# A change to a kernel

A Trainium2 kernel in Tile. Each change is traced through the code before it is run; then its result is given, and at the end why.

## The inputs

From the reference program:

~~~python
D_MODEL = 1024
BATCH = 1
SEQ = 1024
DEPTH = 2
A_HEADS = 4
A_KEY_DIM = 128
A_VAL_DIM = 128
A_KEY_WIDTH = A_HEADS * A_KEY_DIM
A_WIDTH = A_HEADS * A_VAL_DIM
HGRN_CHUNK = 64
B_WIDTH = D_MODEL - A_WIDTH
B_BLOCKS = 8
B_BLOCK_DIM = B_WIDTH // B_BLOCKS
B_CONV = 4
RG_C = 8.0
C_HEADS = 16
C_HEAD_DIM = D_MODEL // C_HEADS
Q_BLOCK = 128
D_FF = 2816
FFN_CONV = 3
EPS = 1e-6
N_EVEN = (DEPTH + 1) // 2
N_ODD = DEPTH // 2
EVEN_SIZES = (A_KEY_WIDTH, A_KEY_WIDTH, A_WIDTH, A_WIDTH, B_WIDTH, B_WIDTH)
EVEN_IN = sum(EVEN_SIZES)
ODD_SIZES = (D_MODEL, D_MODEL, D_MODEL, C_HEADS)
ODD_IN = sum(ODD_SIZES)
kernel_name = 'hybrid_hgrn2_rglru_fox_convffn'
_drawn_inputs = setup_inputs
def setup_inputs(seed: int = 0) -> dict:
    key = jax.random.key(seed)
    ks = jax.random.split(key, 20)
    f32 = jnp.float32
    nrm = jax.random.normal
    a0 = jax.random.uniform(ks[11], (N_EVEN, B_WIDTH), f32, 0.9 ** (1.0 / RG_C), 0.999 ** (1.0 / RG_C))
    return {
        'x': nrm(ks[0], (BATCH, SEQ, D_MODEL), f32),
        'norm_gains': 1.0 + 0.1 * nrm(ks[1], (DEPTH, 4, D_MODEL), f32),
        'even_w_in': nrm(ks[2], (N_EVEN, D_MODEL, EVEN_IN), f32) * D_MODEL ** -0.5,
        'hgrn_lb_logits': 0.1 * nrm(ks[3], (DEPTH + 1, A_KEY_WIDTH), f32),
        'hgrn_norm': 1.0 + 0.1 * nrm(ks[4], (N_EVEN, A_WIDTH), f32),
        'rg_conv_w': nrm(ks[5], (N_EVEN, B_CONV, B_WIDTH), f32) * B_CONV ** -0.5,
        'rg_conv_b': 0.01 * nrm(ks[6], (N_EVEN, B_WIDTH), f32),
        'rg_wa': nrm(ks[7], (N_EVEN, B_BLOCKS, B_BLOCK_DIM, B_BLOCK_DIM), f32) * B_BLOCK_DIM ** -0.5,
        'rg_ba': 0.01 * nrm(ks[8], (N_EVEN, B_WIDTH), f32),
        'rg_wx': nrm(ks[9], (N_EVEN, B_BLOCKS, B_BLOCK_DIM, B_BLOCK_DIM), f32) * B_BLOCK_DIM ** -0.5,
        'rg_bx': 0.01 * nrm(ks[10], (N_EVEN, B_WIDTH), f32),
        'rg_lambda': jnp.log(a0) - jnp.log1p(-a0),
        'even_w_out': nrm(ks[12], (N_EVEN, A_WIDTH + B_WIDTH, D_MODEL), f32) * (A_WIDTH + B_WIDTH) ** -0.5,
        'odd_w_in': nrm(ks[13], (N_ODD, D_MODEL, ODD_IN), f32) * D_MODEL ** -0.5,
        'fox_f_bias': jax.random.uniform(ks[14], (N_ODD, C_HEADS), f32, 1.0, 5.0),
        'odd_w_out': nrm(ks[15], (N_ODD, D_MODEL, D_MODEL), f32) * D_MODEL ** -0.5,
        'ffn_w_up': nrm(ks[16], (DEPTH, D_MODEL, 2 * D_FF), f32) * D_MODEL ** -0.5,
        'ffn_conv_w': nrm(ks[17], (DEPTH, FFN_CONV, 2 * D_FF), f32) * FFN_CONV ** -0.5,
        'ffn_conv_b': 0.01 * nrm(ks[18], (DEPTH, 2 * D_FF), f32),
        'ffn_w_down': nrm(ks[19], (DEPTH, D_FF, D_MODEL), f32) * D_FF ** -0.5,
    }
def setup_inputs(seed=0):
    import zlib
    import numpy as np
    out = dict(_drawn_inputs(seed))
    spreads = {}
    factors = {'hgrn_lb_logits': 8.0, 'rg_ba': 34.946, 'rg_bx': 25.755, 'ffn_conv_b': 4.76}
    for name, (base, spread) in spreads.items():
        noise = np.random.default_rng([zlib.crc32(name.encode()), seed]).standard_normal(out[name].shape)
        drawn = base * np.exp(spread * noise) if base else spread * noise
        out[name] = __import__('jax').numpy.asarray(drawn.astype(out[name].dtype))
    for name, factor in factors.items():
        out[name] = (out[name] * factor).astype(out[name].dtype)
    return out
~~~

## The kernel

This version passes the check below. Parts that the changes do not touch are left out, as marked.

~~~python
from contextlib import ExitStack
import concourse.bass as bass
import concourse.tile as tile
from concourse import mybir
from concourse.masks import make_identity
from concourse._compat import with_exitstack
F32 = mybir.dt.float32
F32R = mybir.dt.float32r
I32 = mybir.dt.int32
U8 = mybir.dt.uint8
AF = mybir.ActivationFunctionType
ALU = mybir.AluOpType
AX = mybir.AxisListType
PSUM = bass.MemoryType.PSUM
DRAM = bass.MemoryType.DRAM
P = 128
D = 1024
T = 1024
KT = D // P
HT = 512
NH = T // HT
# ... lines 22 to 39 left out
    rg_bx: bass.AP,
    rg_lambda: bass.AP,
    even_w_out: bass.AP,
    odd_w_in: bass.AP,
    fox_f_bias: bass.AP,
    odd_w_out: bass.AP,
    ffn_w_up: bass.AP,
    ffn_conv_w: bass.AP,
    ffn_conv_b: bass.AP,
    ffn_w_down: bass.AP,
    out: bass.AP,
):
    nc = tc.nc
    act, dve, pe, pool = nc.scalar, nc.vector, nc.tensor, nc.gpsimd
    const = ctx.enter_context(tc.tile_pool(name="const", bufs=1))
    dram = ctx.enter_context(tc.tile_pool(name="dram", bufs=1, space=DRAM))
    hpool = ctx.enter_context(tc.tile_pool(name="hpool", bufs=4))
    rawp = ctx.enter_context(tc.tile_pool(name="rawp", bufs=3))
# ... lines 58 to 65 stand in the diff
        return psp.tile([P, 4, P], F32, tag="tr", name="tr")
    def scoped(name, bufs, space=None):
        kw = {} if space is None else {"space": space}
        return tc.tile_pool(name=name, bufs=bufs, reuse_waits="tile", **kw)
    x_rows = [x[0, t * P : (t + 1) * P, :] for t in range(8)]
    out_rows = [out[0, t * P : (t + 1) * P, :] for t in range(8)]
    mids = [
        [dram.tile([P, D], F32, tag=f"mid{i}_{t}", name=f"mid{i}_{t}") for t in range(8)]
        for i in range(3)
    ]
    ident = const.tile([P, P], F32, name="ident")
    make_identity(nc, ident)
    def rsqrt(v, n, tagp):
        y = small.tile([P, n], F32, tag=f"ry{n}", name=f"ry_{tagp}")
        c = small.tile([P, n], F32, tag=f"rc{n}", name=f"rc_{tagp}")
        dve.tensor_scalar(
            out=y.bitcast(I32), in0=v.bitcast(I32), scalar1=-0.5, scalar2=float(0x5F3759DF),
            op0=ALU.mult, op1=ALU.add,
        )
        for _ in range(3):
            dve.tensor_tensor(out=c, in0=y, in1=y, op=ALU.mult)
            dve.scalar_tensor_tensor(out=c, in0=c, scalar=-0.5, in1=v, op0=ALU.mult, op1=ALU.mult)
            dve.scalar_tensor_tensor(out=y, in0=c, scalar=1.5, in1=y, op0=ALU.add, op1=ALU.mult)
        return y
    def log1p_into(o, e, tmp, tmp2):
        dve.tensor_scalar(out=tmp, in0=e, scalar1=2.0, scalar2=None, op0=ALU.add)
        dve.reciprocal(out=tmp, in_=tmp)
        dve.tensor_tensor(out=tmp, in0=tmp, in1=e, op=ALU.mult)
        dve.tensor_tensor(out=tmp2, in0=tmp, in1=tmp, op=ALU.mult)
        dve.tensor_scalar(out=o, in0=tmp2, scalar1=1.0 / 15.0, scalar2=None, op0=ALU.mult)
# ... lines 96 to 109 stand in the diff
        dve.tensor_tensor(out=lo, in0=src, in1=hi.bitcast(F32), op=ALU.subtract)
    def mm3(o, wh, wl, xh, xl, start, stop):
# ... lines 112 to 125 stand in the diff
            for i in range(NH)
        ]
    def gain_bcast(pl, l, i, which):
        g = pl.tile([P, D], F32, tag=which, name=f"gain{l}{i}")
        nc.gpsimd.dma_start(out=g, in_=norm_gains[l, i].partition_broadcast(P))
        return g
    def moments(n, parts):
        ss = small.tile([P, n], F32, tag=f"m{n}", name="ss")
        srcs = parts if isinstance(parts, list) else [parts]
        if len(srcs) == 2:
            dve.tensor_tensor(out=ss, in0=srcs[0], in1=srcs[1], op=ALU.add)
            dve.tensor_scalar(out=ss, in0=ss, scalar1=1.0 / D, scalar2=EPS, op0=ALU.mult, op1=ALU.add)
        else:
            dve.tensor_scalar(out=ss, in0=srcs[0], scalar1=1.0 / D, scalar2=EPS, op0=ALU.mult, op1=ALU.add)
        return rsqrt(ss, n, "m")
    def pre_norm(ts, xts, g, h, slot):
        n = len(ts)
        ss = small.tile([P, n], F32, tag=f"ss{n}", name="ss")
        hts = []
        for i in range(n):
            ht = slot("ht")
            act.activation(out=ht, in_=xts[i], func=AF.Square, accum_out=ss[:, i : i + 1])
            hts.append(ht)
        rs = moments(n, ss)
        for i, t in enumerate(ts):
# ... lines 151 to 154 left out
            hh, hl = h[t // 4]
            c0 = (t % 4) * P
            for q in range(2):
                tp = tr()
                for k in range(4):
                    pe.transpose(tp[:, k, :], ht[:, (4 * q + k) * P : (4 * q + k + 1) * P], ident)
                split(hh[:, 4 * q : 4 * q + 4, c0 : c0 + P], hl[:, 4 * q : 4 * q + 4, c0 : c0 + P], tp)
    def tok_proj(half, tiles, wsrc, xsrc, gpost, dst, np_, ps, slot, tail, group):
        nk = len(tiles)
        y0 = []
        ss0 = small.tile([P, 4], F32, tag="ss0", name="ss0")
        ss1 = small.tile([P, 4], F32, tag="ss1", name="ss1")
        for nh in range(2):
            acc = [ps.tile([P, HT], F32, tag="dn", name="dn", bufs=4) for _ in range(4)]
            for k in range(nk):
                w = load_split(wsrc(k, nh), 1)
                at = tiles[k]
                for tt in range(4):
                    ah = at[:, 0, tt * P : (tt + 1) * P]
                    al = at[:, 1, tt * P : (tt + 1) * P]
                    mm3(acc[tt], ah, al, w[:, 0, 0], w[:, 1, 0], k == 0, k == nk - 1)
            if nh == 0:
                for tt in range(4):
                    y = np_.tile([P, HT], F32, tag="y0", name="y0", bufs=4)
                    act.activation(out=y, in_=acc[tt], func=AF.Square, accum_out=ss0[:, tt : tt + 1])
                    dve.tensor_tensor(out=y, in0=acc[tt], in1=gpost[:, :HT], op=ALU.mult)
                    y0.append(y)
                continue
            for t0 in range(0, 4, group):
                tts = range(t0, t0 + group)
                y1s, xts = [], []
                for tt in tts:
                    y1 = slot("y1")
                    act.activation(out=y1[:, HT:], in_=acc[tt], func=AF.Square, accum_out=ss1[:, tt : tt + 1])
                    y1s.append(y1)
                rs = moments(group, [ss0[:, t0 : t0 + group], ss1[:, t0 : t0 + group]])
                for i, tt in enumerate(tts):
# ... lines 192 to 195 left out
                    dve.tensor_tensor(out=y1[:, HT:], in0=acc[tt], in1=gpost[:, HT:], op=ALU.mult)
                    for cs, src in ((slice(0, HT), y0[tt]), (slice(HT, D), y1[:, HT:])):
                        dve.scalar_tensor_tensor(
                            out=y1[:, cs], in0=src, scalar=r, in1=xt[:, cs], op0=ALU.mult, op1=ALU.add
                        )
                    nc.sync.dma_start(out=dst[t], in_=y1)
                    xts.append(y1)
# ... lines 203 to 205 left out
    def ffn(l, h, xsrc, dst, hn):
        with scoped(f"f{l}", 1) as fp, scoped(f"fps{l}", 1, PSUM) as ps:
            gpost = gain_bcast(fp, l, 3, "gpost")
            slot = lambda nm: fp.tile([P, D], F32, tag="act", name=nm, bufs=FT + 2)
# ... lines 210 to 212 left out
            for half in range(NH):
                acts = []
                for f in range(FT):
                    conv = []
                    for s in range(2):
                        c = s * FT + f
                        wt = load_cols(ffn_w_up[l], c * P)
                        u = pj()
                        proj_cols(u, wt, h, half)
                        y = fp.tile([P, HT], F32, tag=f"cv{s}", name=f"cv{s}", bufs=2 - s)
                        act.activation(
                            out=y, in_=u, func=AF.Identity, scale=cw[:, 2, c : c + 1], bias=cw[:, 3, c : c + 1]
                        )
                        for d in (1, 2):
                            wcol = cw[:, 2 - d, c : c + 1]
                            dve.scalar_tensor_tensor(
                                out=y[:, d:], in0=u[:, : HT - d], scalar=wcol, in1=y[:, d:],
                                op0=ALU.mult, op1=ALU.add,
                            )
                            if half:
                                dve.scalar_tensor_tensor(
                                    out=y[:, :d], in0=halo[:, c, 2 - d :], scalar=wcol, in1=y[:, :d],
                                    op0=ALU.mult, op1=ALU.add,
                                )
                        if not half:
                            dve.tensor_copy(halo[:, c, :], u[:, HT - 2 :])
                        conv.append(y)
# ... lines 240 to 242 left out
                    a = fp.tile([P, 2, HT], F32R, tag="act", name="act", bufs=FT + 2)
                    split(a[:, 0], a[:, 1], gt)
                    acts.append(a)
                tok_proj(
                    half, acts,
                    lambda k, nh: ffn_w_down[l, k * P : (k + 1) * P, nh * HT : (nh + 1) * HT].unsqueeze(1),
                    xsrc, gpost, dst, fp, ps, slot, tail, 2,
# ... lines 250 to 256 left out
    fb = const.tile([16, 1], F32, name="fb")
    h = new_h()
    with scoped("i0", 2) as ip:
        g = ip.tile([P, D], F32, tag="gpre", name="g00", bufs=1)
        nc.gpsimd.dma_start(out=g, in_=norm_gains[0, 0].partition_broadcast(P))
        for t0 in range(0, 8, 2):
            xts = []
            for t in (t0, t0 + 1):
                xt = ip.tile([P, D], F32, tag="xt", name="xt", bufs=8)
                nc.sync.dma_start(out=xt, in_=x_rows[t])
                xts.append(xt)
            pre_norm([t0, t0 + 1], xts, g, h, lambda nm: ip.tile([P, D], F32, tag="ht", name=nm, bufs=4))
# ... lines 269 to 283 left out
        tv = pj()[:, :P]
        pe.transpose(tv, vt, ident)
# ... lines 286 to 312 left out
        dve.reciprocal(out=mx, in_=mx)
# ... lines 314 to 332 left out
    with scoped("mix0", 1) as mp:
# ... lines 334 to 337 left out
        with scoped("t0", 1) as tp, scoped("ps0", 1, PSUM) as ps:
# ... lines 339 to 356 left out
            def block_diag(c):
                ws = []
# ... lines 359 to 369 left out
            def hgrn(hd):
                wf = load_cols(w_in, 512 + hd * P)
                keep = []
                lb_c, lbm_c = lb1[:, hd : hd + 1], lbm[:, hd : hd + 1]
                for half in range(NH):
# ... lines 375 to 385 left out
                    k1 = tmp("k1", 2)
# ... lines 387 to 400 left out
                wq = load_cols(w_in, hd * P)
# ... lines 402 to 410 left out
                wv = load_cols(w_in, 1024 + hd * P)
                vs = []
                for half in range(NH):
                    o = pj()
                    proj_cols(o, wv, h, half)
                    vT = tmp("s", 4)
# ... lines 417 to 421 left out
                    act.copy(v, t)
                    vs.append(v)
                wg = load_cols(w_in, 1536 + hd * P)
                sgs = []
                for half in range(NH):
                    o = pj()
                    proj_cols(o, wg, h, half)
                    sg = tmp("sg", 2)
                    act.activation(out=sg, in_=o, func=AF.Sigmoid)
                    sgs.append(sg)
                prev = None
                for half in range(NH):
                    fg, k1, kt = keep[half]
                    q, v, sg = qd[half], vs[half], sgs[half]
                    st = tr()
                    for i in range(4):
                        cs = slice(i * P, (i + 1) * P)
                        pe.matmul(st[:, i, :], k1[:, cs], q[:, cs], start=True, stop=True)
                    sc = scz
                    dve.copy_predicated(sc, mask, st)
                    states = []
                    ups = [ps.tile([P, 4, P], F32, tag="u", name="u", bufs=2) for _ in range(2)]
                    for n in range(8):
                        r0 = 64 * (n % 2)
                        pe.matmul(
                            ups[n % 2][:, n // 2, :], kt[r0 : r0 + 64, n // 2, :], v[r0 : r0 + 64, n // 2, :],
                            start=True, stop=True,
                        )
                    for n in range(8):
                        states.append(prev)
                        s = tp.tile([P, P], F32, tag="S", name="S", bufs=9)
                        u = ups[n % 2][:, n // 2, :]
                        if prev is None:
                            dve.tensor_copy(s, u)
                        else:
                            dve.scalar_tensor_tensor(
                                out=s, in0=prev, scalar=fg[:, 64 * n + 63 : 64 * n + 64], in1=u,
                                op0=ALU.mult, op1=ALU.add,
                            )
                        prev = s
                    om = ps.tile([P, 4, P], F32, tag="o", name="o", bufs=1)
                    for i in range(4):
                        pe.matmul(om[:, i, :], sc[:, i, :], v[:, i, :], start=True, stop=False, skip_group_check=True)
                        for e2 in range(2):
                            s = states[2 * i + e2]
                            if s is None:
                                continue
                            c0 = i * P + 64 * e2
                            pe.matmul(
                                om[64 * e2 : 64 * e2 + 64, i, :], q[:, c0 : c0 + 64], s,
                                start=False, stop=(e2 == 1), skip_group_check=True,
# ... lines 473 to 475 left out
                    ss = small.tile([P, 4], F32, tag="ss4", name="ss4")
                    dve.tensor_reduce(out=ss, in_=on, axis=AX.X, op=ALU.add)
                    dve.tensor_scalar(out=ss, in0=ss, scalar1=1.0 / P, scalar2=EPS, op0=ALU.mult, op1=ALU.add)
# ... lines 479 to 482 left out
                    oT = tr()
                    for i in range(4):
                        pe.transpose(oT[:, i, :], on[:, i, :], ident)
                    dve.scalar_tensor_tensor(
                        out=sg, in0=oT.rearrange("p a b -> p (a b)"), scalar=hg[:, hd : hd + 1], in1=sg,
# ... lines 488 to 490 left out
                    split(m[:, 0], m[:, 1], sg)
            rh = tp.tile([P, 4, 3], F32, tag="rh", name="rh")
            hs = {}
            def rg_x(c):
                wx = load_cols(w_in, 2048 + c * P)
                cc = slice(c, c + 1)
                bd = block_diag(c)
                prev = None
                for half in range(NH):
                    o = pj()
                    proj_cols(o, wx, h, half)
                    xf = tmp("xf")
                    act.activation(out=xf, in_=o, func=AF.Identity, scale=cvw[:, 3, cc], bias=cvb[:, cc])
                    for d in (1, 2, 3):
                        wcol = cvw[:, 3 - d, cc]
                        dve.scalar_tensor_tensor(
                            out=xf[:, d:], in0=o[:, : HT - d], scalar=wcol, in1=xf[:, d:],
                            op0=ALU.mult, op1=ALU.add,
                        )
                        if half:
                            dve.scalar_tensor_tensor(
                                out=xf[:, :d], in0=rh[:, c, 3 - d :], scalar=wcol, in1=xf[:, :d],
                                op0=ALU.mult, op1=ALU.add,
                            )
                    if not half:
                        dve.tensor_copy(rh[:, c, :], o[:, HT - 3 :])
                    gates = []
                    for nm, w, bias in (("a", bd[0], rba), ("x", bd[1], rbx)):
                        gp = ps.tile([P, HT], F32, tag="g", name="g", bufs=1)
                        pe.matmul(gp, w, xf, start=True, stop=True)
                        gt = tmp(f"g{nm}")
                        act.activation(out=gt, in_=gp, func=AF.Sigmoid, bias=bias[:, cc])
                        gates.append(gt)
# ... lines 524 to 526 left out
                    act.activation(out=a, in_=ra, func=AF.Exp, scale=sp8n[:, cc])
# ... lines 528 to 530 left out
                    dve.scalar_tensor_tensor(out=w, in0=w, scalar=1.0, in1=ra, op0=ALU.add, op1=ALU.mult)
                    act.activation(out=w, in_=w, func=AF.Sqrt)
                    dve.tensor_tensor(out=w, in0=w, in1=ix, op=ALU.mult)
                    hh = tmp("hs", 3)
                    dve.tensor_tensor_scan(
                        hh, a, w, 0.0 if prev is None else prev[:, HT - 1 : HT], ALU.mult, ALU.add
                    )
                    prev = hh
                    hs[c, half] = hh
            def rg_y(c):
                wy = load_cols(w_in, 2560 + c * P)
                for half in range(NH):
                    o = pj()
                    proj_cols(o, wy, h, half)
                    gy = tmp("s", 4)
                    act.activation(out=gy, in_=o, func=AF.Gelu_apprx_tanh)
                    hh = hs.pop((c, half))
                    dve.tensor_tensor(out=gy, in0=gy, in1=hh, op=ALU.mult)
                    m = mix[4 + c][half]
                    split(m[:, 0], m[:, 1], gy)
# ... lines 551 to 562 left out
        h2 = new_h()
        with scoped("n0", 1) as np_, scoped("psn0", 1, PSUM) as ps:
            gpost = gain_bcast(np_, 0, 1, "gpost")
            slot = lambda nm: np_.tile([P, D], F32, tag="sl", name=nm, bufs=8)
            ps_t = tail_to(h2, gain_bcast(np_, 0, 2, "gpre"), slot)
            for half in range(NH):
                tok_proj(
                    half, [mix[k][half] for k in range(8)],
                    lambda k, nh: even_w_out[0, k * P : (k + 1) * P, nh * HT : (nh + 1) * HT].unsqueeze(1),
                    x_rows, gpost, mids[0], np_, ps, slot, ps_t, 2,
                )
    h3 = new_h()
    ffn(0, h2, mids[0], mids[1], h3)
    w_in1 = odd_w_in[0]
    with ExitStack() as st1:
        od = [[dram.tile([P, HT], F32, tag=f"od{j}_{i}", name=f"od{j}_{i}") for i in range(NH)] for j in range(8)]
        with scoped("a1", 1) as ap, scoped("aps", 1, PSUM) as ps:
# ... lines 580 to 587 stand in the diff
            prefix = pfx.rearrange("p (a b) -> p a b", b=8)
            pool.memset(negs, 1.0)
            pool.affine_select(
                out=negs, in_=negs, pattern=[[1, P]], compare_op=ALU.is_gt, fill=0.0,
                base=0, channel_multiplier=-1,
            )
            dve.tensor_copy(cmask, negs)
            pool.memset(negs, NEG)
            pool.memset(ones, 1.0)
            pool.memset(prefix, 1.0)
            pool.affine_select(
                out=prefix, in_=prefix, pattern=[[8, 16], [1, 8]], compare_op=ALU.is_gt, fill=0.0,
                base=0, channel_multiplier=-1,
            )
            pool.affine_select(
# ... lines 603 to 771 stand in the diff
            slot = lambda nm: np_.tile([P, D], F32, tag="sl", name=nm, bufs=8)
            ps_t = tail_to(h4, gain_bcast(np_, 1, 2, "gpre"), slot)
            for half in range(NH):
                ms = []
                for j in range(8):
                    m = np_.tile([P, 2, HT], F32R, tag="m1", name="m1", bufs=14)
                    oj = rawp.tile([P, HT], F32, tag="raw", name="oj")
                    nc.sync.dma_start(out=oj, in_=od[j][half])
                    split(m[:, 0], m[:, 1], oj)
                    ms.append(m)
                tok_proj(
                    half, ms,
                    lambda k, nh: odd_w_out[0, k * P : (k + 1) * P, nh * HT : (nh + 1) * HT].unsqueeze(1),
                    mids[1], gpost, mids[2], np_, ps, slot, ps_t, 2,
                )
    ffn(1, h4, mids[2], out_rows, None)
_INS = [
# ... lines 789 to 793 left out
def kernel(**inputs):
# ... lines 795 to 797 left out
    from concourse import mybir as _mybir
    from concourse.bass_utils import run_bass_kernel_spmd as _run
    nc = _bacc.Bacc("TRN2", target_bir_lowering=False, num_devices=1)
    arrays, args = {}, []
    for name in _INS:
        a = _np.ascontiguousarray(inputs[name])
        arrays[f"in_{name}_dram"] = a
        args.append(nc.dram_tensor(f"in_{name}_dram", a.shape, _mybir.dt.from_np(a.dtype), kind="ExternalInput").ap())
    for i, (shape, dtype) in enumerate(_OUTS):
        dt = _mybir.dt.from_np(_np.dtype(dtype))
        args.append(nc.dram_tensor(f"out_{i}_dram", shape, dt, kind="ExternalOutput").ap())
# ... lines 809 to 813 left out
~~~

## The check

Each version is built for the chip and then run in the instruction-level simulator with its race detector on. The run must end, and the outputs must be finite and agree with the reference within bounds. A version can fail by a data race, a semaphore race, a deadlock, NaN or inf, wrong values, a read of memory that it has not written, or a refusal by the build. The simulator fills memory that was never written with NaN and refuses most reads of bytes that still belong to an earlier tile. Tile gives a tile its slot at its first write; tiles of one tag take their slots in the order in which the code first writes them, while other ready work may be reordered; a deadlock over slots is found when the kernel is built.

## Change 1, to the kernel above

~~~diff
--- before.py
+++ after.py
@@ -58,8 +58,7 @@
     wp = ctx.enter_context(tc.tile_pool(name="wp", bufs=4))
     small = ctx.enter_context(tc.tile_pool(name="small", bufs=3))
     psp = ctx.enter_context(tc.tile_pool(name="psp", bufs=2, space=PSUM))
-    wps = [wp]
-    turn = [0]
+    low = [False]
     def pj():
         return psp.tile([P, HT], F32, tag="pj", name="pj")
     def tr():
@@ -96,14 +95,16 @@
         for n in (13, 11, 9, 7, 5, 3):
             dve.scalar_tensor_tensor(out=o, in0=o, scalar=1.0 / n, in1=tmp2, op0=ALU.add, op1=ALU.mult)
         dve.scalar_tensor_tensor(out=o, in0=o, scalar=1.0, in1=tmp, op0=ALU.add, op1=ALU.mult)
-    def load_split(src, a):
+    def load_split(src, a, alloc=None):
         b = HT // a
         raw = rawp.tile([P, a, b], F32, tag="raw", name="raw")
         nc.sync.dma_start(out=raw, in_=src)
-        turn[0] += 1
-        hl = wps[turn[0] % len(wps)].tile([P, 2, a, b], F32R, tag="hl", name="hl")
+        if alloc is None:
+            hl = wp.tile([P, 2, a, b], F32R, tag="hl", name="hl")
+        else:
+            hl = alloc([P, 2, a, b])
         act.copy(hl[:, 0], raw)
-        dve.tensor_tensor(out=hl[:, 1], in0=raw, in1=hl[:, 0].bitcast(F32), op=ALU.subtract)
+        (pool if low[0] else dve).tensor_tensor(out=hl[:, 1], in0=raw, in1=hl[:, 0].bitcast(F32), op=ALU.subtract)
         return hl
     def split(hi, lo, src):
         act.copy(hi, src)
@@ -112,14 +113,18 @@
         pe.matmul(o, wh, xh, start=start, stop=False)
         pe.matmul(o, wh, xl, start=False, stop=False)
         pe.matmul(o, wl, xh, start=False, stop=stop)
-    def load_cols(w, c0):
+    def load_cols(w, c0, alloc=None):
         wr = w[:, c0 : c0 + P].rearrange("(k p) c -> p k c", p=P)
-        return [load_split(wr[:, 4 * i : 4 * i + 4, :], 4) for i in range(2)]
-    def proj_cols(o, wt, h, half):
+        return [load_split(wr[:, 4 * i : 4 * i + 4, :], 4, alloc) for i in range(2)]
+    def proj_steps(o, wt, h, half):
         hh, hl = h[half]
         for k in range(KT):
             w = wt[k // 4]
             mm3(o, w[:, 0, k % 4], w[:, 1, k % 4], hh[:, k, :], hl[:, k, :], k == 0, k == KT - 1)
+            yield
+    def proj_cols(o, wt, h, half):
+        for _ in proj_steps(o, wt, h, half):
+            pass
     def new_h():
         return [
             tuple(hpool.tile([P, KT, HT], F32R, tag="hT", name=f"h{s}{i}") for s in "hl")
@@ -580,8 +585,8 @@
             qa = dram.tile([16, 4, T], F32R, tag="qa", name="qa")
             ka = dram.tile([16, 4, T], F32R, tag="ka", name="ka")
             zd = dram.tile([16, T], F32, tag="zd", name="zd")
-            segs = ap.tile([P, 8, P], F32, tag="pt", name="segs", bufs=4)
-            crs = ap.tile([P, 5, P], F32R, tag="pt", name="crs", bufs=4)
+            segs = ap.tile([P, 8, P], F32, tag="pt", name="segs", bufs=3)
+            crs = ap.tile([P, 5, P], F32R, tag="pt", name="crs", bufs=3)
             cmask = ap.tile([P, P], U8, tag="cmask", name="cmask")
             negs = ap.tile([P, P], F32, tag="negs", name="negs")
             z, e, s1, s2, ls, ones, pfx, c = (segs[:, i, :] for i in range(8))
@@ -603,169 +608,273 @@
                 out=prefix, in_=prefix, pattern=[[-8, 16], [0, 8]], compare_op=ALU.is_ge, fill=0.0,
                 base=0, channel_multiplier=1,
             )
-            wf = wp.tile([P, KT, P], F32R, tag="hl", name="wf")
-            wr = rawp.tile([P, KT, 16], F32, tag="raw", name="wfr")
-            nc.sync.dma_start(out=wr, in_=w_in1[:, 3072:3088].rearrange("(k p) c -> p k c", p=P))
-            pool.memset(wf.bitcast(F32), 0.0)
-            split(wf[:, :, 0:16], wf[:, :, 32:48], wr)
-            for half in range(NH):
-                o = pj()
-                hh, hl = h3[half]
-                for k in range(KT):
-                    pe.matmul(o, wf[:, k, :], hh[:, k, :], start=(k == 0), stop=False)
-                    pe.matmul(o, wf[:, k, :], hl[:, k, :], start=False, stop=(k == KT - 1))
-                zt = ap.tile([16, HT], F32, tag="p", name="zt", bufs=2)
-                act.copy(zt, o[32:48, :])
-                dve.scalar_tensor_tensor(out=zt, in0=o[0:16, :], scalar=fb, in1=zt, op0=ALU.add, op1=ALU.add)
-                nc.sync.dma_start(out=zd[:, half * HT : (half + 1) * HT], in_=zt)
-            nc.sync.dma_start(out=z, in_=zd.rearrange("h (s c) -> (h s) c", c=P))
-            dve.scalar_tensor_tensor(out=e, in0=z, scalar=-1.0, in1=z, op0=ALU.mult, op1=ALU.min)
-            act.activation(out=e, in_=e, func=AF.Exp)
-            log1p_into(ls, e, s1, s2)
-            dve.tensor_scalar(out=z, in0=z, scalar1=0.0, scalar2=None, op0=ALU.min)
-            dve.scalar_tensor_tensor(out=ls, in0=ls, scalar=-2.0, in1=z, op0=ALU.mult, op1=ALU.add)
-            dve.tensor_tensor_scan(s1, ones, ls, 0.0, ALU.mult, ALU.add)
-            off = pj()
-            pe.matmul(off[:, 0:2], pfx, s1[:, P - 2 : P], start=True, stop=True)
-            offs = small.tile([P, 1], F32, tag="offs", name="offs", bufs=1)
-            dve.tensor_copy(offs, off[:, 1:2])
-            for n, (sign, dst, r0) in enumerate(((1.0, qa, 2), (-1.0, ka, 0))):
-                dve.tensor_scalar(out=c, in0=s1, scalar1=offs, scalar2=sign, op0=ALU.add, op1=ALU.mult)
-                split(crs[:, 2 * n], crs[:, 2 * n + 1], c)
-                for i in range(2):
-                    nc.gpsimd.dma_start(
-                        out=dst[:, r0 + i, :].rearrange("h (s c) -> h s c", c=P), in_=crs[:, 2 * n + i, :]
-                    )
-            onr = crs[:, 4, :]
-            dve.tensor_copy(onr, ones)
-            for dst, r0 in ((qa, 0), (ka, 2)):
-                for i in range(2):
-                    nc.gpsimd.dma_start(
-                        out=dst[:, r0 + i, :].rearrange("h (s c) -> h s c", c=P), in_=onr
-                    )
-            def project(j):
-                wq = load_cols(w_in1, j * P)
-                q1 = [ap.tile([P, T], F32R, tag="q1", name="q1", bufs=4) for _ in range(2)]
-                q2 = [ap.tile([P, T], F32R, tag="q2", name="q2", bufs=4) for _ in range(2)]
-                for i in range(2):
-                    nc.gpsimd.dma_start(out=q2[i][64:68, :], in_=qa[2 * j + i])
+            def small_tile(tag, n, bufs, dt=F32):
+                return ap.tile([P, n], dt, tag=tag, name=tag, bufs=bufs)
+            def forget_gates():
+                wf = ap.tile([P, KT, P], F32R, tag="k1o", name="wf", bufs=2)
+                wr = rawp.tile([P, KT, 16], F32, tag="raw", name="wfr")
+                nc.sync.dma_start(out=wr, in_=w_in1[:, 3072:3088].rearrange("(k p) c -> p k c", p=P))
+                pool.memset(wf.bitcast(F32), 0.0)
+                split(wf[:, :, 0:16], wf[:, :, 32:48], wr)
                 for half in range(NH):
                     o = pj()
-                    proj_cols(o, wq, h3, half)
-                    cs = slice(half * HT, (half + 1) * HT)
+                    hh, hl = h3[half]
+                    for k in range(KT):
+                        pe.matmul(o, wf[:, k, :], hh[:, k, :], start=(k == 0), stop=False)
+                        pe.matmul(o, wf[:, k, :], hl[:, k, :], start=False, stop=(k == KT - 1))
+                    zt = ap.tile([16, HT], F32, tag="vT", name="zt", bufs=1)
+                    act.copy(zt, o[32:48, :])
+                    dve.scalar_tensor_tensor(out=zt, in0=o[0:16, :], scalar=fb, in1=zt, op0=ALU.add, op1=ALU.add)
+                    nc.sync.dma_start(out=zd[:, half * HT : (half + 1) * HT], in_=zt)
+                nc.sync.dma_start(out=z, in_=zd.rearrange("h (s c) -> (h s) c", c=P))
+                dve.scalar_tensor_tensor(out=e, in0=z, scalar=-1.0, in1=z, op0=ALU.mult, op1=ALU.min)
+                act.activation(out=e, in_=e, func=AF.Exp)
+                log1p_into(ls, e, s1, s2)
+                dve.tensor_scalar(out=z, in0=z, scalar1=0.0, scalar2=None, op0=ALU.min)
+                dve.scalar_tensor_tensor(out=ls, in0=ls, scalar=-2.0, in1=z, op0=ALU.mult, op1=ALU.add)
+                dve.tensor_tensor_scan(s1, ones, ls, 0.0, ALU.mult, ALU.add)
+                onr = crs[:, 4, :]
+                dve.tensor_copy(onr, ones)
+                for dst, r0 in ((qa, 0), (ka, 2)):
                     for i in range(2):
-                        mine = slice(64 * i, 64 * i + 64)
-                        oth = slice(64 - 64 * i, 128 - 64 * i)
-                        act.mul(q1[i][mine, cs], o[mine, :], 0.125)
-                        act.mul(q1[i][oth, cs], o[mine, :], 0.125)
-                        dve.scalar_tensor_tensor(
-                            out=q2[i][0:64, cs], in0=o[mine, :], scalar=0.125,
-                            in1=q1[i][mine, cs].bitcast(F32), op0=ALU.mult, op1=ALU.subtract,
+                        nc.gpsimd.dma_start(out=dst[:, r0 + i, :].rearrange("h (s c) -> h s c", c=P), in_=onr)
+            def forget_gates2():
+                off = pj()
+                pe.matmul(off[:, 0:2], pfx, s1[:, P - 2 : P], start=True, stop=True)
+                offs = small.tile([P, 1], F32, tag="offs", name="offs", bufs=1)
+                dve.tensor_copy(offs, off[:, 1:2])
+                for n, (sign, dst, r0) in enumerate(((1.0, qa, 2), (-1.0, ka, 0))):
+                    dve.tensor_scalar(out=c, in0=s1, scalar1=offs, scalar2=sign, op0=ALU.add, op1=ALU.mult)
+                    split(crs[:, 2 * n], crs[:, 2 * n + 1], c)
+                    for i in range(2):
+                        nc.gpsimd.dma_start(
+                            out=dst[:, r0 + i, :].rearrange("h (s c) -> h s c", c=P), in_=crs[:, 2 * n + i, :]
                         )
-                wk = load_cols(w_in1, D + j * P)
-                k1 = [ap.tile([P, T], F32R, tag="k1", name="k1", bufs=4) for _ in range(2)]
-                k2 = [ap.tile([P, T], F32R, tag="k2", name="k2", bufs=4) for _ in range(2)]
+            proj = {}
+            later = []
+            MINE = [slice(0, 64), slice(64, 128)]
+            def evac_q(j, half, o):
+                cs = slice(half * HT, (half + 1) * HT)
+                q1, q2 = proj[j]["q"]
                 for i in range(2):
-                    nc.gpsimd.dma_start(out=k2[i][64:68, :], in_=ka[2 * j + i])
-                for half in range(NH):
-                    o = pj()
-                    proj_cols(o, wk, h3, half)
-                    cs = slice(half * HT, (half + 1) * HT)
-                    for i in range(2):
-                        mine = slice(64 * i, 64 * i + 64)
-                        oth = slice(64 - 64 * i, 128 - 64 * i)
-                        act.copy(k1[i][mine, cs], o[mine, :])
-                        dve.tensor_tensor(
-                            out=k1[i][oth, cs], in0=o[mine, :], in1=k1[i][mine, cs].bitcast(F32), op=ALU.subtract
-                        )
-                        act.copy(k2[i][0:64, cs], o[mine, :])
-                wv = load_cols(w_in1, 2 * D + j * P)
-                vs = [ap.tile([P, 8, P], F32R, tag="v", name="v", bufs=4) for _ in range(2)]
-                for half in range(NH):
-                    o = pj()
-                    proj_cols(o, wv, h3, half)
-                    vT = ap.tile([P, HT], F32, tag="vT", name="vT", bufs=1)
-                    act.copy(vT, o)
-                    t = tr()
+                    mine, oth = MINE[i], MINE[1 - i]
+                    act.mul(q1[i][mine, cs], o[mine, :], 0.125)
+                    nc.sync.dma_start(out=q1[i][oth, cs].bitcast(F32), in_=q1[i][mine, cs].bitcast(F32))
+                    dve.scalar_tensor_tensor(
+                        out=q2[i][0:64, cs], in0=o[mine, :], scalar=0.125,
+                        in1=q1[i][mine, cs].bitcast(F32), op0=ALU.mult, op1=ALU.subtract,
+                    )
+            def evac_k(j, half, o):
+                cs = slice(half * HT, (half + 1) * HT)
+                k1, k2 = proj[j]["k"]
+                for i in range(2):
+                    mine, oth = MINE[i], MINE[1 - i]
+                    act.copy(k1[i][mine, cs], o[mine, :])
+                    nc.sync.dma_start(out=k2[i][0:64, cs].bitcast(F32), in_=k1[i][mine, cs].bitcast(F32))
+                    dve.tensor_tensor(
+                        out=k1[i][oth, cs], in0=o[mine, :], in1=k1[i][mine, cs].bitcast(F32), op=ALU.subtract
+                    )
+            def evac_v(j, half, o):
+                vT = small_tile("vT", HT, 1)
+                act.copy(vT, o)
+                vs = proj[j]["v"]
+                def finish():
+                    t = pj().rearrange("p (a b) -> p a b", b=P)
                     for i in range(4):
                         pe.transpose(t[:, i, :], vT[:, i * P : (i + 1) * P], ident)
                     kb = slice(4 * half, 4 * half + 4)
                     for i in range(2):
-                        mine = slice(64 * i, 64 * i + 64)
-                        oth = slice(64 - 64 * i, 128 - 64 * i)
+                        mine, oth = MINE[i], MINE[1 - i]
                         split(vs[i][:, kb, mine], vs[i][:, kb, oth], t[:, :, mine])
-                return q1, q2, k1, k2, vs
-            def attend(j, i, q1, q2, k1, k2, v, oT):
-                mine = slice(64 * i, 64 * i + 64)
-                oth = slice(64 - 64 * i, 128 - 64 * i)
-                for g4 in range(4):
-                    pr = []
+                    if half:
+                        proj[j]["ready"] = True
+                later.append([4, finish])
+            EVAC = {"q": evac_q, "k": evac_k, "v": evac_v}
+            COL = {"q": 0, "k": D, "v": 2 * D}
+            def run_later(force=False):
+                for it in later:
+                    it[0] -= 1
+                while later and (force or later[0][0] <= 0):
+                    later.pop(0)[1]()
+            def project(j, order):
+                pr = proj[j] = {"ready": False, "scores": False}
+                ws = {}
+                par = "eo"[j % 2]
+                for nm, half in order:
+                    if nm not in ws:
+                        alloc = None
+                        if j == 0 and nm == "v":
+                            alloc = lambda shape: ap.tile(shape, F32R, tag="vo", name="w0", bufs=2)
+                        ws[nm] = load_cols(w_in1, COL[nm] + j * P, alloc)
+                        if nm == "v":
+                            pr["v"] = [
+                                ap.tile([P, 8, P], F32R, tag=f"v{par}", name="v", bufs=2) for _ in range(2)
+                            ]
+                        else:
+                            pr[nm] = [
+                                [small_tile(f"{nm}{n}{par}", T, 2, F32R) for _ in range(2)] for n in (1, 2)
+                            ]
+                    o = pj()
+                    for _ in proj_steps(o, ws[nm], h3, half):
+                        run_later()
+                        yield
+                    EVAC[nm](j, half, o)
+                    if nm == "k" and half:
+                        pr["scores"] = True
+                        if j:
+                            aug(j)
+            def aug(j):
+                for nm, src in (("q", qa), ("k", ka)):
+                    for i in range(2):
+                        nc.gpsimd.dma_start(out=proj[j][nm][1][i][64:68, :], in_=src[2 * j + i])
+            GORD = [(0, 0), (1, 3), (0, 1), (1, 2), (1, 1), (0, 2), (1, 0), (0, 3)]
+            LOOK = 3
+            def attention():
+                groups = [(j, i, g4) for j in range(8) for i, g4 in GORD]
+                units, pieces = [], []
+                for gi, (j, i, g4) in enumerate(groups):
+                    first = len(units)
+                    units += [(gi, u) for u in range(g4 + 1)]
                     for b in (2 * g4, 2 * g4 + 1):
-                        nk = (b + 1) * P
-                        qs = slice(b * P, nk)
-                        nm = small.tile([P, 2], F32, tag="nm", name="nm")
-                        sm = small.tile([P, 2], F32, tag="sm", name="sm")
-                        p = ap.tile([P, T], F32, tag="p", name="p", bufs=2)
-                        lgs = []
-                        for c, c0 in enumerate(range(0, nk, HT)):
-                            n = min(HT, nk - c0)
-                            cs = slice(c0, c0 + n)
-                            lg = ps.tile([P, HT], F32, tag="lg", name="lg", bufs=3)
-                            pe.matmul(lg[:, :n], q1[:, qs], k1[:, cs], start=True, stop=False)
-                            pe.matmul(lg[:, :n], q2[0:68, qs], k2[0:68, cs], start=False, stop=True)
-                            if c0 + n == nk:
-                                dve.copy_predicated(lg[:, n - P : n], cmask, negs)
-                            dve.tensor_reduce(
-                                out=nm[:, c : c + 1], in_=lg[:, :n], axis=AX.X, op=ALU.max, negate=True
-                            )
-                            lgs.append((lg, n, cs))
-                        if len(lgs) == 2:
-                            dve.tensor_tensor(out=nm[:, 0:1], in0=nm[:, 0:1], in1=nm[:, 1:2], op=ALU.min)
-                        for c, (lg, n, cs) in enumerate(lgs):
-                            act.activation(
-                                out=p[:, cs], in_=lg[:, :n], func=AF.Exp, bias=nm[:, 0:1], accum_out=sm[:, c : c + 1]
-                            )
-                        if len(lgs) == 2:
-                            dve.tensor_tensor(out=sm[:, 0:1], in0=sm[:, 0:1], in1=sm[:, 1:2], op=ALU.add)
-                        sm = sm[:, 0:1]
-                        dve.reciprocal(out=sm, in_=sm)
-                        dve.tensor_scalar(out=p[:, :nk], in0=p[:, :nk], scalar1=sm, scalar2=None, op0=ALU.mult)
-                        pr.append(p)
-                    o = ps.tile([P, 256], F32, tag="o", name="o", bufs=1)
-                    for u in range(g4 + 1):
-                        last = u == g4
-                        t = tr().rearrange("p a b -> p (a b)")
-                        kb = 2 * u
-                        for e2 in range(2):
-                            pe.transpose(t[:, e2 * P : e2 * P + P], pr[e2][:, kb * P : kb * P + P], ident)
-                        n = 256
-                        for e2 in ((1,) if last else (0, 1)):
-                            pe.transpose(t[:, n : n + P], pr[e2][:, kb * P + P : kb * P + 2 * P], ident)
-                            n += P
-                        pt = ap.tile([P, 2, HT], F32R, tag="pt", name="pt", bufs=4)
-                        split(pt[:, 0, :n], pt[:, 1, :n], t[:, :n])
-                        for s in range(2):
-                            pe.matmul(
-                                o, v[:, kb, :], pt[:, s, 0:256], start=(u == 0 and s == 0), stop=False,
-                                skip_group_check=True,
-                            )
-                        oc = o[:, 128:256] if last else o
-                        for s in range(2):
-                            pe.matmul(
-                                oc, v[:, kb + 1, :], pt[:, s, 256:n], start=False, stop=(last and s == 1),
-                                skip_group_check=True,
-                            )
-                    gs = slice(256 * g4, 256 * g4 + 256)
-                    ot = ap.tile([P, 256], F32, tag="ot", name="ot", bufs=1)
-                    act.copy(ot[mine, :], o[oth, :])
-                    dve.tensor_tensor(out=oT[mine, gs], in0=o[mine, :], in1=ot[mine, :], op=ALU.add)
-                    if g4 % 2 and i:
-                        nc.sync.dma_start(out=od[j][g4 // 2], in_=oT[:, (g4 // 2) * HT : (g4 // 2 + 1) * HT])
-            for j in range(8):
-                q1, q2, k1, k2, vs = project(j)
-                oT = ap.tile([P, T], F32, tag="oT", name="oT")
-                for i in range(2):
-                    attend(j, i, q1[i], q2[i], k1[i], k2[i], vs[i], oT)
+                        for c0 in range(0, (b + 1) * P, HT):
+                            pieces.append([first - LOOK, gi, b, c0])
+                nxt, cnt = 10**9, 0
+                for pc in reversed(pieces):
+                    st_ = min(pc[0], nxt)
+                    if st_ == nxt and cnt == 2:
+                        st_ -= 1
+                    cnt = cnt + 1 if st_ == nxt else 1
+                    nxt = pc[0] = st_
+                prs = [{} for _ in groups]
+                outs = {}
+                pend = []
+                def score(gi, b, c0):
+                    j, i, g4 = groups[gi]
+                    q1, q2 = (proj[j]["q"][n][i] for n in range(2))
+                    k1, k2 = (proj[j]["k"][n][i] for n in range(2))
+                    nk = (b + 1) * P
+                    qs = slice(b * P, nk)
+                    st = prs[gi].setdefault(b, {"lgs": []})
+                    if c0 == 0:
+                        st["nm"] = small.tile([P, 2], F32, tag="nm", name="nm", bufs=6)
+                        st["sm"] = small.tile([P, 2], F32, tag="sm", name="sm", bufs=6)
+                        st["p"] = small_tile("pl", T, 3) if b >= 4 else small_tile("ps", HT, 2)
+                    nm, sm, p = st["nm"], st["sm"], st["p"]
+                    n = min(HT, nk - c0)
+                    cs = slice(c0, c0 + n)
+                    lg = ps.tile([P, HT], F32, tag="lg", name="lg", bufs=3)
+                    pe.matmul(lg[:, :n], q1[:, qs], k1[:, cs], start=True, stop=False)
+                    pe.matmul(lg[:, :n], q2[0:68, qs], k2[0:68, cs], start=False, stop=True)
+                    if c0 + n == nk:
+                        dve.copy_predicated(lg[:, n - P : n], cmask, negs)
+                    x0 = c0 // HT
+                    dve.tensor_reduce(
+                        out=nm[:, x0 : x0 + 1], in_=lg[:, :n], axis=AX.X, op=ALU.max, negate=True
+                    )
+                    lgs = st["lgs"]
+                    lgs.append((lg, n, cs))
+                    if c0 + n < nk:
+                        return
+                    if len(lgs) == 2:
+                        dve.tensor_tensor(out=nm[:, 0:1], in0=nm[:, 0:1], in1=nm[:, 1:2], op=ALU.min)
+                    for x0, (lg, n, cs) in enumerate(lgs):
+                        act.activation(
+                            out=p[:, cs], in_=lg[:, :n], func=AF.Exp, bias=nm[:, 0:1], accum_out=sm[:, x0 : x0 + 1]
+                        )
+                    if len(lgs) == 2:
+                        dve.tensor_tensor(out=sm[:, 0:1], in0=sm[:, 0:1], in1=sm[:, 1:2], op=ALU.add)
+                    dve.reciprocal(out=sm[:, 0:1], in_=sm[:, 0:1])
+                    dve.tensor_scalar(out=p[:, :nk], in0=p[:, :nk], scalar1=sm[:, 0:1], scalar2=None, op0=ALU.mult)
+                def turn_unit(gi, u):
+                    j, i, g4 = groups[gi]
+                    pr = [prs[gi][2 * g4 + e2]["p"] for e2 in range(2)]
+                    last = u == g4
+                    t = tr().rearrange("p a b -> p (a b)")
+                    kb = 2 * u
+                    for e2 in range(2):
+                        pe.transpose(t[:, e2 * P : e2 * P + P], pr[e2][:, kb * P : kb * P + P], ident)
+                    n = 256
+                    for e2 in ((1,) if last else (0, 1)):
+                        pe.transpose(t[:, n : n + P], pr[e2][:, kb * P + P : kb * P + 2 * P], ident)
+                        n += P
+                    pt = ap.tile([P, 2, HT], F32R, tag="pt", name="pt", bufs=3)
+                    split(pt[:, 0, :n], pt[:, 1, :n], t[:, :n])
+                    return gi, u, pt, n
+                def weigh_unit(gi, u, pt, n):
+                    j, i, g4 = groups[gi]
+                    v = proj[j]["v"][i]
+                    mine, oth = MINE[i], MINE[1 - i]
+                    last = u == g4
+                    kb = 2 * u
+                    if u == 0:
+                        outs[gi] = ps.tile([P, 256], F32, tag="o", name="o", bufs=1)
+                    o = outs[gi]
+                    for s in range(2):
+                        pe.matmul(
+                            o, v[:, kb, :], pt[:, s, 0:256], start=(u == 0 and s == 0), stop=False,
+                            skip_group_check=True,
+                        )
+                    oc = o[:, 128:256] if last else o
+                    for s in range(2):
+                        pe.matmul(
+                            oc, v[:, kb + 1, :], pt[:, s, 256:n], start=False, stop=(last and s == 1),
+                            skip_group_check=True,
+                        )
+                    if last:
+                        ot = small_tile("ot", 256, 3)
+                        act.copy(ot[mine, :], o[oth, :])
+                        dve.tensor_tensor(out=ot[mine, :], in0=o[mine, :], in1=ot[mine, :], op=ALU.add)
+                        c0 = 256 * (g4 % 2)
+                        nc.sync.dma_start(out=od[j][g4 // 2][mine, c0 : c0 + 256], in_=ot[mine, :])
+                at = 0
+                for n in range(len(units) + 1):
+                    while at < len(pieces) and pieces[at][0] <= n:
+                        _, gi, b, c0 = pieces[at]
+                        at += 1
+                        yield groups[gi][0], "s", n
+                        score(gi, b, c0)
+                    if n < len(units):
+                        yield groups[units[n][0]][0], "t", n
+                        pend.append(turn_unit(*units[n]))
+                    if len(pend) == 2 or n == len(units):
+                        yield groups[pend[0][0]][0], "w", n
+                        weigh_unit(*pend.pop(0))
+            with tc.manual_schedule(engines={nc.tensor.engine}):
+                def fill():
+                    for j in range(1, 8):
+                        yield from project(j, [(nm, half) for nm in "qkv" for half in range(NH)])
+                    run_later(True)
+                    yield
+                first = project(0, [(nm, half) for half in range(NH) for nm in "qkv"])
+                for n, _ in enumerate(first):
+                    if n == 23:
+                        forget_gates()
+                run_later(True)
+                low[0] = True
+                filler = fill()
+                for n in range(8):
+                    next(filler)
+                forget_gates2()
+                aug(0)
+                for n in range(20):
+                    next(filler)
+                done = 28
+                credit, rate, cur = 0.0, 0.0, -1
+                for j, kind, n in attention():
+                    pos = n - 20 * (n // 20)
+                    if n // 20 > cur:
+                        cur = n // 20
+                        rate = max(48 * (cur + 1) - done, 0) / 54.0
+                    credit += rate if pos < 17 else 0.75
+                    while credit >= 1.0:
+                        credit -= 1.0
+                        if next(filler, 0) != 0:
+                            done += 1
+                    while j not in proj or not proj[j]["ready" if kind == "w" else "scores"]:
+                        if next(filler, 0) == 0:
+                            break
+                        done += 1
+            low[0] = False
         h4 = new_h()
         with scoped("n1", 1) as np_, scoped("psn1", 1, PSUM) as ps:
             gpost = gain_bcast(np_, 1, 1, "gpost")
~~~

### Trace

1. Hunks in order.
- `wps`/`turn` become `low = [False]`.
- `load_split` gains `alloc`; its low half goes to `pool` when `low[0]` is set.
- `load_cols` passes `alloc`; `proj_cols` now drains a generator, `proj_steps`.
- `segs`/`crs`: tag `pt` goes from 4 to 3 slots.
- The odd layer is rewritten: `forget_gates`, `forget_gates2`, evacuations with sync DMAs, parity tags such as `q1e`/`q1o`, `later` callbacks, score/turn/weigh pieces, `pl`, `ps` and `ot` tiles, and a PE order fixed by `manual_schedule`. Any other use of `wps` in left-out lines cannot be judged.

2. Operands of `load_split`. `pool.tensor_tensor(out=hl[:, 1], in0=raw, in1=hl[:, 0]...)` touches SBUF only, so the rule against GpSimd in PSUM holds. `low[0]` is set only after project 0's loads and cleared after the block. Closed for memory; F32R output on this engine is not stated by the Trainium skill.

3. New DMAs. `q1[i][oth, cs].bitcast(F32)` from `q1[i][mine, cs].bitcast(F32)` goes on `nc.sync`. The Trainium skill's DMA page says a float32r destination always casts and a cast needs GpSimd; both sides are bitcast to F32, so there is no cast. The value equals the former `act.mul` to `oth`. `k2[0:64]` likewise receives the rounded `k1` value that `act.copy` used to write. Both sources are written by the ACT line just above. Closed.

4. Slots of `pj` (2) around `n == 23`. Project 0 yields 8 times per entry: q0 is 0..7, k0 8..15, v0 16..23. `forget_gates()` is therefore emitted with v0's `o` full and not evacuated. Can it deadlock? v0 holds one slot. Half 0 of the gates takes the other, and both reads of it (`act.copy(zt...)` and the add) are emitted there, so it is freed. Half 1 takes that freed slot. `zt` shares tag `vT` (1 slot): zt0 goes out by DMA, then zt1, then v0's `vT`. None of the zt steps needs v0's bank. A strict rotation of slots would close a cycle through `vT`, but slots are granted from the free pool at first write, so there is none.

5. `finish` runs after four steps of the next entry and takes a second `pj` slot while `o` is partly accumulated. The old v bank was released by `act.copy(vT, o)`, emitted earlier. The two tiles are in different banks, so a `start=True` in one does not clear the other's bits. `forget_gates2` comes after 8 filler steps, with project 1's q0 bank held; `off` takes the other and is freed by `dve.tensor_copy(offs, ...)`. Closed.

6. Borrowed tags. `wf` is [P,8,128] F32R, 4096 B, in `k1o`, as large as a `k1` tile. Its readers precede project 1's first `k1` write. `w0` tiles in `vo` (2 slots, 4096 B) are last read in project 0's v1 steps; project 1's `v` is first written in its `finish`, later. `wp` holds q and k of project 0, exactly 4 tiles. For `pt`, segs and crs hold two of three; their last uses are in `forget_gates2`, emitted before `turn_unit(0)`. Closed.

7. Who writes before scores? `q2[0:68]` reads rows 64..67. For j=0, `aug(0)` is emitted before `attention()`; for j≥1, `aug(j)` follows the k half-1 evacuation, in the same resume that sets `scores`. `qa`/`ka` rows are all emitted by `forget_gates2` (data rows) and `forget_gates` (ones). Project 1 reaches `aug` after 32 steps, beyond the 8. Closed.

8. Score placement. Groups have 1,4,2,3,2,3,1,4 units, starts 0,1,5,7,10,12,15,16. The reverse pass gives piece positions -4,-4 | -3,-3,-2,-2 | 2,2 | 3,3,4,4 | 7,7 | 8,8,9,9 | 11,11 | 12,12,13,13, then 16,16 | 17,17,18,18 for the next j.

9. Does a `p` slot block PE with its own release behind it?
- `ps` (2): at n=11 both slots belong to the group on units 10,11, and `turn_unit(11)` follows the scores. The two scores fill two `lg` banks of three; PE itself is not stopped, transposes run, the slots free.
- `pl` (3): at n=4 the b5 tile waits for `turn_unit(4)`, with two `lg` banks held and no further score before it. At n=13, b7 waits for `turn_unit(14)`; no piece sits at 14. At n=18 the wait is for `turn_unit(19)`; the next pieces are at 22.
So at most two `lg` banks stay stuck, and the needed transposes are reached. At n=0 six pieces share three `lg` banks, but their four `p` tiles have free slots. `nm`/`sm` have 6 buffers. Closed.

10. Filler pacing against parity tags. Steady events with pos<17: 17 turns + 17 weighs + 20 scores = 54, which is the divisor. So project cur+1 ends near pos 17; the last ten events at 0.75 give about 7 steps of project cur+2. Its q evacuation needs step 9, and all scores of `cur` were emitted by unit 13, so the `q`/`k` readers are ahead in PE order. `v` of that parity is written far later, after the last weigh at n=20(cur+1). The `while` for `ready` needs only four steps past 48. For j=7, `run_later(True)` at the filler's end sets `ready`. No cycle found.

11. Weights and output. The `o` bank (1 buffer) gets `start` only at u=0,s=0; the last unit has n=384, so `pt[:, s, 256:n]` matches `o[:,128:256]`. `pend` keeps two `pt` tiles in three slots. `ot[mine]` is fully written before the DMA to `od[j][g4 // 2][mine, c0 : c0 + 256]`; each (i, g4) fills one disjoint quarter, four per `od` tile. The order in `GORD` covers all eight pairs. Closed.

12. Space. The `ap` change: `pl`+`ps` 16384 against 8192, `ot` +2048, `oT` -4096, `pt` -4096, a net +2048 B, plus small `nm`/`sm` growth. The rest of const and small is partly unseen, so the total cannot be formed; printed pools reach about 204416 B of about 212992. PSUM: pj 2 + tr 2 + lg 3 + o 1 = 8 banks, unchanged.

13. Weighing. No missing writer and no value change appeared. The riskiest new access is the pair of gate tiles at `n == 23` sharing `pj` and `vT` with an unevacuated v0; it closes on the reads of `o` inside `forget_gates`, which free the second bank. What remains is a build refusal or a slot cycle depending on unseen allocator behaviour. The forecast is a pass.

Verdict before the run: it passes the check (chance of passing: 73 in 100).

### Result

The version passed the check.

## Why change 1 passed

A near version deadlocked:

~~~text
DeadlockException: Deadlock detected!
Tile wf_9775 (needed by I-9778, InstMemset from kernel.py::617) is waiting for a slot of tag 'hl' of pool 'wp' (bufs=4); all of that tag's slots are held by hl_9650, hl_9655, hl_9695, hl_9700.
Tile raw_10049 (needed by I-10050, InstDMACopy from kernel.py::101) is waiting for a slot of tag 'raw' (without tag= or offset=, a tile's tag is its name) of pool 'rawp' (bufs=3); all of that tag's slots are held by raw_9955, raw_9960, wfr_9776.
If the tiles on a line above must be live at the same time, raise bufs= for their tag or give some of them another tag.
  line 918, in kernel: with _tile.TileContext(nc) as tc:
~~~

From that version to this one:

~~~diff
--- before.py
+++ after.py
@@ -612,5 +612,5 @@
                 return ap.tile([P, n], dt, tag=tag, name=tag, bufs=bufs)
             def forget_gates():
-                wf = wp.tile([P, KT, P], F32R, tag="hl", name="wf")
+                wf = ap.tile([P, KT, P], F32R, tag="k1o", name="wf", bufs=2)
                 wr = rawp.tile([P, KT, 16], F32, tag="raw", name="wfr")
                 nc.sync.dma_start(out=wr, in_=w_in1[:, 3072:3088].rearrange("(k p) c -> p k c", p=P))
~~~

The easiest place to break is the slot of `wf`. `project(0, ...)` runs half-major, q, k, v and then q, k, v again, and `forget_gates()` is emitted at `n == 23`, after half 0 only. The q and k weights, two `hl` tiles each, fill all four slots of `wp` and are still to be read by the half-1 steps. The v weights avoid that pool through `alloc`, in tag `vo`.

The near version took `wf` from `wp`, tag `hl`. Its message has `wf_9775` waiting for that tag with four `hl` tiles holding it, likely those q and k weights. Under `manual_schedule` the gate matmuls stand ahead of the half-1 q and k matmuls on PE. They need `wf`, and the slots free only behind them. The `raw` line is likely a consequence: `wfr_9776` cannot be split until `wf` exists.

Here `wf` takes `k1o`, two slots of 4096 B, equal to its 8 × 128 × 4 B. No `k1` tile of odd parity is written until project 1's first k evacuation, after the gate matmuls in PE order.

Before the change `wf` also came from `wp`, but ahead of every `project(j)`, with no live `hl` tile read after it. The rule is from code and message: a tag's slots must not all be held by tiles that need work ordered behind the waiter.

The trace in hindsight. The forecast was right. Step 6 decided it: it put `wf` in `k1o`, matched 4096 B, set its readers before project 1's first `k1` write, and counted `wp` as full with "exactly 4 tiles". It did not join these into the cycle that `k1o` prevents, and step 13 named `pj` and `vT` as the riskiest sharing instead. 

Recounting confirms the piece positions, the 54 events, the net 2048 B, the 204416 B and the eight PSUM banks. The pass agrees with step 4, which ruled out a strict rotation of slots, and settles step 12's total, which could not be formed from the printed lines. The chip was not run.

To carry over. When a block is moved into the middle of a manually ordered matmul stream, list for each tile its matmuls need the live tiles holding that tag's slots, and check that not every slot is held by a tile with a later reader behind the block on PE.
